# A change to a kernel

A Trainium2 kernel in raw Bass. Each change is traced through the code before it is run; then its result is given, and at the end why.

## The inputs

From the reference program:

~~~python
D_MODEL = 1024
BATCH = 1
SEQ = 512
DEPTH = 2
HEAD_DIM = 64
D_MIX = D_MODEL
M_HEADS = 4
M_CHUNK = 64
G_HEADS = 4
G_CHUNK = 64
CONV_K = 4
N_HEADS = 8
N_KV_HEADS = 2
N_GROUP = N_HEADS // N_KV_HEADS
CMP_BLOCK = 32
CMP_STRIDE = 16
CMP_HIDDEN = 256
SLC_BLOCK = 64
N_SELECTED = 16
WINDOW = 512
Q_BLOCK = 128
ROPE_THETA = 10000.0
D_FF = 2816
EPS = 1e-6
NEG = -1e30
BIG = 1e30
M_WIDTH = M_HEADS * HEAD_DIM
G_WIDTH = G_HEADS * HEAD_DIM
N_WIDTH = N_HEADS * HEAD_DIM
KV_WIDTH = N_KV_HEADS * HEAD_DIM
M_IN = 4 * M_WIDTH + 2 * M_HEADS
G_IN = 4 * G_WIDTH + 2 * G_HEADS
N_IN = N_WIDTH + 6 * KV_WIDTH + 3 * N_HEADS
IN_WIDTH = M_IN + G_IN + N_IN
kernel_name = 'hybrid_mlstm_gdn_nsa_macaron'
_drawn_inputs = setup_inputs
def setup_inputs(seed: int = 0) -> dict:
    key = jax.random.key(seed)
    ks = jax.random.split(key, 20)
    f32 = jnp.float32
    nrm = lambda k, shape, s: jax.random.normal(k, shape, f32) * s
    x = nrm(ks[0], (BATCH, SEQ, D_MODEL), 1.0)
    c = nrm(ks[1], (BATCH, D_MODEL), 1.0)
    ada_w = nrm(ks[2], (DEPTH, D_MODEL, 9 * D_MODEL), 0.5 * D_MODEL ** -0.5)
    ada_b = nrm(ks[3], (DEPTH, 9 * D_MODEL), 0.01)
    norm_w = 1.0 + nrm(ks[4], (DEPTH, 3, D_MODEL), 0.02)
    ffn_w_up = nrm(ks[5], (DEPTH, 2, D_MODEL, 2 * D_FF), D_MODEL ** -0.5)
    ffn_w_down = nrm(ks[6], (DEPTH, 2, D_FF, D_MODEL), D_FF ** -0.5)
    w_in = nrm(ks[7], (DEPTH, D_MODEL, IN_WIDTH), D_MODEL ** -0.5)
    w_out = nrm(ks[8], (DEPTH, D_MIX, D_MODEL), D_MIX ** -0.5)
    i_b = nrm(ks[9], (DEPTH, 1, M_HEADS), 0.01)
    f_b = 3.0 + nrm(ks[10], (DEPTH, 1, M_HEADS), 0.1)
    mlstm_gate_b = jnp.concatenate([i_b, f_b], axis=1)
    mlstm_norm_w = 1.0 + nrm(ks[11], (DEPTH, HEAD_DIM), 0.02)
    gdn_conv_w = nrm(ks[12], (DEPTH, CONV_K, 3 * G_WIDTH), CONV_K ** -0.5)
    gdn_a_log = jnp.log(jax.random.uniform(ks[13], (DEPTH, G_HEADS), f32, 1.0, 16.0))
    dt = jnp.exp(jax.random.uniform(ks[14], (DEPTH, G_HEADS), f32, math.log(1e-3), math.log(1e-1)))
    gdn_dt_bias = dt + jnp.log(-jnp.expm1(-dt))
    gdn_norm_w = 1.0 + nrm(ks[15], (DEPTH, HEAD_DIM), 0.02)
    nsa_qk_norm = 1.0 + nrm(ks[16], (DEPTH, 4, HEAD_DIM), 0.02)
    nsa_cmp_pos = nrm(ks[17], (DEPTH, 2, CMP_BLOCK, HEAD_DIM), 0.02)
    nsa_cmp_w1 = nrm(ks[18], (DEPTH, 2, CMP_BLOCK * HEAD_DIM, CMP_HIDDEN), (CMP_BLOCK * HEAD_DIM) ** -0.5)
    nsa_cmp_w2 = nrm(ks[19], (DEPTH, 2, CMP_HIDDEN, HEAD_DIM), CMP_HIDDEN ** -0.5)
    return {'x': x, 'c': c, 'ada_w': ada_w, 'ada_b': ada_b, 'norm_w': norm_w,
            'ffn_w_up': ffn_w_up, 'ffn_w_down': ffn_w_down, 'w_in': w_in, 'w_out': w_out,
            'mlstm_gate_b': mlstm_gate_b, 'mlstm_norm_w': mlstm_norm_w,
            'gdn_conv_w': gdn_conv_w, 'gdn_a_log': gdn_a_log, 'gdn_dt_bias': gdn_dt_bias,
            'gdn_norm_w': gdn_norm_w, 'nsa_qk_norm': nsa_qk_norm, 'nsa_cmp_pos': nsa_cmp_pos,
            'nsa_cmp_w1': nsa_cmp_w1, 'nsa_cmp_w2': nsa_cmp_w2}
def setup_inputs(seed=0):
    import zlib
    import numpy as np
    out = dict(_drawn_inputs(seed))
    spreads = {}
    factors = {'ada_b': 4.539,
     'norm_w': 5.795,
     'mlstm_norm_w': 58.288,
     'gdn_a_log': 2.956,
     'gdn_norm_w': 8.0,
     'nsa_qk_norm': 8.0,
     'nsa_cmp_pos': 8.0}
    for name, (base, spread) in spreads.items():
        noise = np.random.default_rng([zlib.crc32(name.encode()), seed]).standard_normal(out[name].shape)
        drawn = base * np.exp(spread * noise) if base else spread * noise
        out[name] = jnp.asarray(drawn.astype(out[name].dtype))
    for name, factor in factors.items():
        out[name] = (out[name] * factor).astype(out[name].dtype)
    return out
~~~

## The kernel

This version passes the check below. Parts that the changes do not touch are left out, as marked.

~~~python
from contextlib import ExitStack
import numpy as np
import concourse.bass as bass
# ... lines 4 to 9 stand in the diff
D_MODEL, SEQ, DEPTH = 1024, 512, 2
D_FF = 2816
HD = 64
KT = D_MODEL // P
TT = SEQ // P
FT = D_FF // P
EPS = 1e-6
NEG = -1e30
M_HEADS, G_HEADS, N_HEADS, N_KV = 4, 4, 8, 2
GROUP = N_HEADS // N_KV
# ... lines 20 to 32 left out
C_KWN = C_VS + KV_W
C_VWN = C_KWN + KV_W
C_NG = C_VWN + KV_W
TOK_W = C_NG + 3 * N_HEADS
N_PG = 8
PG = TOK_W // N_PG
N_CONV = 3 * G_HEADS * HD // P
# ... lines 40 to 51 stand in the diff
    CONST_W += _w
def constants():
    p, f = np.arange(P)[:, None], np.arange(P)[None, :]
    c = {}
    c["ident"] = (p == f)
    c["ones"] = np.ones((P, P))
    c["upper"] = (p <= f)
    c["decay_sel"] = np.concatenate([(p > f), -1.0 * (p <= f)], 1)
    c["ident2"] = np.concatenate([(p == f), (p == f)], 1)
    c["causal"] = np.concatenate([np.zeros((P, SEQ - P)), np.where(f <= p, 0.0, NEG)], 1)
# ... lines 62 to 66 left out
    half = HD // 2
# ... lines 68 to 86 left out
def at(t, i):
    dims = " ".join("xyz"[:len(t.shape) - 2])
    return t[:, bass.ds(i, 1)].rearrange(f"p a {dims} -> p (a {dims.split()[0]}) {' '.join(dims.split()[1:])}")
def dram(t, *idx):
    n = len(idx)
    v = t[tuple(bass.ds(i, 1) for i in idx)]
    lead = " ".join("abc"[:n])
    return v.rearrange(f"{lead} p n -> ({lead} p) n")
class Stage:
    def __init__(self, nc):
        self.nc, self.ctx, self.nums = nc, ExitStack(), []
    def __enter__(self):
        self.ctx.__enter__()
        return self
    def sem(self, name):
        s = self.ctx.enter_context(self.nc.semaphore(name, num=FIRST_SEM + len(self.nums)))
        self.nums.append(s.num)
# ... lines 104 to 111 stand in the diff
        return self.ctx.__exit__(*a)
def load_stage(nc, e, x_t, c_t, const):
    with Stage(nc) as st:
        loaded, = st.sems("loaded")
        with nc.Block() as block:
# ... lines 117 to 187 stand in the diff
        (self.squared, self.summed, self.rooted, self.scaled, self.ready) = st.sems(
            " ".join(f"{n}{tag}" for n in "squared sumsq_ready root_ready scaled h_ready".split()))
        self.rstd = st.sb("rstd" + tag, [P, SEQ])
        self.root = st.sb("root" + tag, [P, SEQ])
    def scalar(self, act):
        nc, e = self.nc, self.e
        for k in range(KT):
            nc.scalar.activation(e.h[:, k], e.x[:, k], ACT.Square).then_inc(self.squared, 1)
        act.wait_ge(self.summed, 1)
        nc.scalar.activation(self.root[:], e.bank[7][:], ACT.Sqrt, bias=e.eps[:, 0:1], scale=1.0 / D_MODEL).then_inc(self.rooted, 1)
        for k in range(KT):
            act.wait_ge(self.scaled, k + 1)
            nc.scalar.activation(e.h[:, k], e.h[:, k], ACT.Identity, scale=e.coef[:, self.sub, k:k + 1],
                                 bias=e.mod[:, 3 * self.sub * KT + k:3 * self.sub * KT + k + 1]).then_inc(self.ready, 1)
    def tensor(self, pe):
        for k in range(KT):
            pe.wait_ge(self.squared, k + 1)
            last = self.nc.tensor.matmul(self.e.bank[7][:], self.e.k("ones"), self.e.h[:, k], start=k == 0, stop=k == KT - 1)
        last.then_inc(self.summed, 1)
    def vector(self, dve):
        nc, e = self.nc, self.e
        dve.wait_ge(self.rooted, 1)
        nc.vector.reciprocal(self.rstd[:], self.root[:])
# ... lines 211 to 300 stand in the diff
        taps = st.sb("taps", [P, N_CONV, CONV_K])
        pad = st.sb("conv_pad", [P, 2, SEQ + CONV_K - 1])
        acc = st.sb("conv_acc", [P, 2, SEQ])
        with nc.Block() as block:
            @block.sync
            def _(sp):
                def load_tok(n, b):
                    sp.dma_start(wt[:, b].rearrange("p k n -> p (k n)"), dram(w_tok, L, n)).then_inc(tok_loaded[b], 16)
                def load_ch(n, b):
                    sp.dma_start(wc[:, b].rearrange("p k n -> p (k n)"), dram(w_conv, L, n)).then_inc(ch_loaded[b], 16)
                for b in range(2):
                    load_tok(b, b)
# ... lines 313 to 318 stand in the diff
                        load_tok(i * 2 + b, b)
                with sp.Fori(1, N_CONV // 2) as i:
# ... lines 321 to 326 stand in the diff
                pe.wait_ge(norm.ready, KT)
                with pe.Fori(0, N_PG // 2) as i:
                    for b in range(2):
                        pe.wait_ge(tok_loaded[b], i * 16 + 16)
                        for t in range(TT):
                            pe.wait_ge(odd_free if t % 2 else even_free, i * 4 + b * 2 + t // 2 + 1)
                            for k in range(KT):
                                last = nc.tensor.matmul(e.bank[t][:, 0:PG], e.h[:, k, t * P:(t + 1) * P], wt[:, b, k],
                                                        start=k == 0, stop=k == KT - 1)
                            last.then_inc(tok_ready, 1)
                with pe.Fori(0, N_CONV // 2) as i:
                    for b in range(2):
                        pe.wait_ge(ch_loaded[b], i * 16 + 16)
                        pe.wait_ge(padded, i * 2 + b + 1)
                        for k in range(KT):
                            last = nc.tensor.matmul(e.bank[4 + b][:], wc[:, b, k], e.h[:, k], start=k == 0, stop=k == KT - 1)
                        last.then_inc(ch_ready, 1)
            @block.scalar
            def _(act):
                act.sem_inc(even_free, 2)
                act.sem_inc(padded, 2)
                act.sem_inc(conv_out, 2)
                norm.scalar(act)
                with act.Fori(0, N_PG // 2) as i:
                    for b in range(2):
                        for t in (0, 2):
                            act.wait_ge(tok_ready, i * 8 + b * 4 + t + 1)
                            nc.scalar.activation(e.proj[:, t, bass.ds((i * 2 + b) * PG, PG)], e.bank[t][:, 0:PG],
                                                 ACT.Copy).then_inc(even_free, 1)
                act.wait_ge(pad_zero, 1)
                with act.Fori(0, N_CONV // 2) as i:
                    for b in range(2):
                        act.wait_ge(ch_ready, i * 2 + b + 1)
                        act.wait_ge(convolved, i * 2 + b + 1)
                        nc.scalar.activation(pad[:, b, CONV_K - 1:], e.bank[4 + b][:], ACT.Copy).then_inc(padded, 1)
                        act.wait_ge(convolved, i * 2 + b + 3)
                        nc.scalar.activation(at(e.conv, i * 2 + b), acc[:, b], ACT.Silu).then_inc(conv_out, 1)
            @block.vector
            def _(dve):
                dve.sem_inc(odd_free, 2)
                dve.sem_inc(convolved, 2)
                nc.vector.memset(pad[:, :, 0:CONV_K - 1], 0.0).then_inc(pad_zero, 1)
# ... lines 369 to 386 left out
def out_stage(nc, e, L, w_out):
    with Stage(nc) as st:
# ... lines 389 to 392 left out
        with nc.Block() as block:
            @block.sync
            def _(sp):
                for b in range(2):
                    sp.dma_start(wo[:, b].rearrange("p k n -> p (k n)"), dram(w_out, L, b)).then_inc(w_loaded[b], 16)
                with sp.Fori(1, KT // 2) as i:
                    for b in range(2):
                        sp.wait_ge(out_ready, i * 2 + b - 1)
                        sp.dma_start(wo[:, b].rearrange("p k n -> p (k n)"), dram(w_out, L, i * 2 + b)).then_inc(w_loaded[b], 16)
            @block.tensor
            def _(pe):
# ... lines 404 to 419 left out
            def _(act):
                for k in range(0, KT, 2):
                    act.wait_ge(turned, k + 1)
                    nc.scalar.activation(yt[:, k], e.bank[k % 4][:], ACT.Copy).then_inc(y_even, 1)
            @block.vector
            def _(dve):
# ... lines 426 to 429 left out
                with dve.Fori(0, KT // 2) as i:
                    for b in range(2):
                        dve.wait_ge(out_ready, i * 2 + b + 1)
                        xm = at(e.x, i * 2 + b)
# ... lines 434 to 437 left out
def mlstm_stage(nc, e, L, gate_b, head_norm_w):
    H = M_HEADS
    with Stage(nc) as st:
# ... lines 441 to 446 left out
        sb = lambda n, s: st.sb("m_" + n, s)
        gb = sb("gate_b", [P, 2 * H])
        nw = sb("norm_w", [P, 2 * HD])
# ... lines 450 to 471 left out
        with nc.Block() as block:
            @block.sync
            def _(sp):
                sp.dma_start(gb[:], dram(gate_b, L).broadcast_to([P, 2 * H])).then_inc(small, 16)
                sp.dma_start(nw[:], dram(head_norm_w, L).broadcast_to([P, 2 * HD])).then_inc(small, 16)
            @block.gpsimd
            def _(pool):
# ... lines 479 to 502 left out
            def _(act):
# ... lines 504 to 528 left out
            def _(pe):
# ... lines 530 to 538 left out
                nc.tensor.matmul(e.bank[0][:, TT * H:2 * TT * H], e.k("ones"), lf[:], start=True, stop=True).then_inc(cum_ready, 1)
                pe.wait_ge(cum_out, 1)
                with pe.Fori(0, H) as h:
# ... lines 542 to 552 left out
                    def turn(i):
# ... lines 554 to 577 left out
            def _(dve):
# ... lines 579 to 654 left out
def delta_stage(nc, e, L, g_decay, head_norm_w):
    H = G_HEADS
    W = H * P
    with Stage(nc) as st:
# ... lines 659 to 666 left out
        sb = lambda n, s: st.sb("g_" + n, s)
        gd = sb("decay", [P, 2 * H])
        nw = sb("norm_w", [P, 2 * HD])
# ... lines 670 to 673 left out
        raw = sb("raw", [P, 3 * H, HD])
# ... lines 675 to 699 left out
        with nc.Block() as block:
            @block.sync
            def _(sp):
                sp.dma_start(gd[:], dram(g_decay, L).broadcast_to([P, 2 * H])).then_inc(small, 16)
                sp.dma_start(nw[:], dram(head_norm_w, L).broadcast_to([P, 2 * HD])).then_inc(small, 16)
            @block.gpsimd
            def _(pool):
                pool.wait_ge(prepared, TT)
                for n in range(LEVELS):
                    for c in range(TT):
                        pool.wait_ge(t1_ready, n * TT + c)
                        m = e.k("levels")[:, n * P:(n + 1) * P].unsqueeze(1)
                        nc.gpsimd.tensor_tensor(h4(am[:, c]), h4(aT[:, c]), m.broadcast_to([P, H, P]), ALU.mult).then_inc(masked, 1)
            @block.scalar
            def _(act):
# ... lines 715 to 754 left out
            def _(pe):
# ... lines 756 to 788 left out
                with pe.Fori(0, LEVELS) as n:
# ... lines 790 to 796 left out
                    def join(c):
                        pe.wait_ge(t1_out, n * TT + c + 1)
                        if c >= 2:
                            pe.wait_ge(inverted, n * TT + c - 1)
                        for h in range(H):
                            hs = slice(h * P, (h + 1) * P)
                            mm(h4(e.bank[2 + 2 * (c % 2)][:])[:, h], t1[:, c, hs], xT[:, c, hs], start=True, stop=True)
                            last = mm(h4(e.bank[3 + 2 * (c % 2)][:])[:, h], xT[:, c, hs], t1[:, c, hs], start=True, stop=True)
                        last.then_inc(dx_ready, 1)
# ... lines 806 to 841 left out
            def _(dve):
# ... lines 843 to 857 left out
                with dve.Fori(0, TT) as c:
# ... lines 859 to 885 left out
                    col = lambda t: t[:, bass.ds(c, 1)].rearrange("p a h n -> p (a h) n")
# ... lines 887 to 941 left out
def nsa_stage(nc, e, L, qk_norm, cmp_pos, cmp_w1, cmp_w2):
    NQ, NK = N_HEADS, 2 * N_KV
    NH = NQ + NK
    NC = N_CMP
    PAIRS = CMP_BLOCK // 2
    HT = CMP_HIDDEN // P
    with Stage(nc) as st:
# ... lines 949 to 956 left out
        sb = lambda n, s: st.sb("n_" + n, s)
# ... lines 958 to 969 left out
        ks, kr = sb("kc_ss", [NC, N_KV]), sb("kc_rs", [NC, N_KV])
# ... lines 971 to 985 left out
        half = HD // 2
# ... lines 987 to 997 left out
        with nc.Block() as block:
            @block.sync
            def _(sp):
                sp.dma_start(qw[:].rearrange("p a d -> p (a d)"), dram(qk_norm, L).broadcast_to([P, 4 * HD])).then_inc(small, 16)
                sp.dma_start(pos[:].rearrange("p a b -> p (a b)"), dram(cmp_pos, L)).then_inc(small, 16)
                sp.dma_start(w1[:].rearrange("p a b c -> p (a b c)"), dram(cmp_w1, L)).then_inc(w1_loaded, 16)
                sp.dma_start(w2[:].rearrange("p a b c -> p (a b c)"), dram(cmp_w2, L)).then_inc(w2_loaded, 16)
            @block.gpsimd
            def _(pool):
                nc.gpsimd.memset(vcb[:], 0.0).then_inc(blk_zero, 1)
                nc.gpsimd.memset(cp[:], 0.0).then_inc(blk_zero, 1)
                pool.wait_ge(qk_out_v, NH // 2)
                pool.wait_ge(qk_out_a, NH // 2)
                with pool.Fori(0, GROUP) as g:
                    pool.wait_ge(score_ready, g * 16)
                    nc.gpsimd.tensor_copy(qs[:], qT[:].rearrange("p (k g) s -> p k g s", k=N_KV)[:, :, bass.ds(g, 1)].rearrange("p k a s -> p k (a s)")).then_inc(q_copied, 1)
            @block.scalar
            def _(act):
# ... lines 1016 to 1050 left out
            def _(pe):
# ... lines 1052 to 1104 left out
                with pe.Fori(0, GROUP) as g:
# ... lines 1106 to 1112 left out
                    def turn(j, t):
# ... lines 1114 to 1146 left out
            def _(dve):
# ... lines 1148 to 1246 left out
                with dve.Fori(0, GROUP) as g:
                    def mask_max(j):
                        for t in range(TT):
# ... lines 1250 to 1253 left out
                            v.tensor_tensor_reduce(sm[:, j % 2, t, 0:n], e.bank[t][:, 0:n], causal[:, SEQ - n:], 1.0, -3.0e38,
                                                   ALU.add, ALU.max, mx[:, j % 2, t:t + 1]).then_inc(masked, 1)
                        dve.drain()
                        v.tensor_scalar(nm[:, j % 2], mx[:, j % 2], -SCALE, None, ALU.mult).then_inc(max_ready, 1)
                    def finish(j):
# ... lines 1259 to 1266 left out
                        gate = ng[:, :, bass.ds((br + 1) * NQ + kv * GROUP + g, 1)].rearrange("p t a -> p (t a)")
# ... lines 1268 to 1273 left out
                        v.tensor_tensor(yh, yh, om[:], ALU.add).then_inc(combined, 1)
# ... lines 1275 to 1282 left out
def store_stage(nc, e, out):
    with Stage(nc) as st:
        stored, = st.sems("stored")
        with nc.Block() as block:
            @block.sync
            def _(sp):
                sp.dma_start(out, e.x[:].rearrange("p k n -> p (k n)")).then_inc(stored, 16)
                sp.wait_ge(stored, 16)
def decoder_kernel(nc, x_t, c_t, const, ada_w, ada_b, norm_w, w_up, w_down, w_tok, w_conv, conv_w, w_out,
                   m_gate_b, head_norm_w, g_decay, qk_norm, cmp_pos, cmp_w1, cmp_w2, out):
    with ExitStack() as ctx:
        def sb(name, shape):
            return ctx.enter_context(nc.sbuf_tensor(name, shape, F32))
        e = Env()
# ... lines 1297 to 1321 stand in the diff
        *lead, K, N = w.shape
        v = w.reshape(*lead, K // P, P, N // n, n)
        d = len(lead)
        return v.transpose(*range(d), d + 2, d + 1, d, d + 3).reshape(*lead, N // n, P, K // P * n)
    def cols(v):
        *lead, K = v.shape
        return np.moveaxis(v.reshape(*lead, K // P, P), -1, -2)
    o = {}
# ... lines 1330 to 1341 stand in the diff
    tok_cols = np.concatenate([w[:, :, :m_in], w[:, :, m_in + 3 * g_w:]], 2)
    o["w_tok"] = kpn(tok_cols, PG)
    o["w_conv"] = kpn(conv_cols, P)
    o["conv_w"] = a["gdn_conv_w"].transpose(0, 2, 1).reshape(DEPTH, N_CONV, P, CONV_K).transpose(0, 2, 1, 3).reshape(DEPTH, P, -1)
    o["w_out"] = kpn(a["w_out"], P)
    o["m_gate_b"] = a["mlstm_gate_b"].reshape(DEPTH, 1, -1)
    o["head_norm_w"] = np.stack([a["mlstm_norm_w"], a["gdn_norm_w"]], 1).reshape(DEPTH, 1, -1)
    o["g_decay"] = np.concatenate([a["gdn_a_log"], a["gdn_dt_bias"]], 1).reshape(DEPTH, 1, -1)
    o["qk_norm"] = a["nsa_qk_norm"].reshape(DEPTH, 1, -1)
# ... lines 1351 to 1366 left out
~~~

## The check

Each version is built for the chip and then run in the instruction-level simulator with its race detector on. The run must end, and the outputs must be finite and agree with the reference within bounds. A version can fail by a data race, a semaphore race, a deadlock, NaN or inf, wrong values, a read of memory that it has not written, or a refusal by the build. The simulator fills memory that was never written with NaN and refuses most reads of bytes that still belong to an earlier tile.

## Change 1, to the kernel above

~~~diff
--- before.py
+++ after.py
@@ -4,6 +4,7 @@
 import concourse.mybir as mybir
 from concourse.alu_op_type import AluOpType as ALU
 F32 = mybir.dt.float32
+F32R = mybir.dt.float32r
 ACT = mybir.ActivationFunctionType
 AX = mybir.AxisListType
 P = 128
@@ -40,12 +41,14 @@
 CONV_K = 4
 FIRST_SEM = 110
 LEVELS = 6
-ADA_CH = 18
-ADA_SLOTS = 3
+ADA_SLOTS = 4
+ADA_HEAD = 2 * KT
+ADA_UP, ADA_DOWN = 4, 3
 CONST_PARTS = [("ident", P), ("ones", P), ("upper", P), ("decay_sel", 2 * P), ("ident2", 2 * P),
                ("causal", SEQ), ("causal_t", P), ("level0", P), ("levels", LEVELS * P),
                ("cos", TT * HD), ("sin", TT * HD), ("cmp_cos", HD), ("cmp_sin", HD),
                ("cmp_mask", TT * N_CMP), ("cmp_any", TT)]
+BASE_W = 2 * P
 CONST_AT, CONST_W = {}, 0
 for _n, _w in CONST_PARTS:
     CONST_AT[_n] = (CONST_W, _w)
@@ -104,8 +107,8 @@
         return s
     def sems(self, names):
         return [self.sem(n) for n in names.split()]
-    def sb(self, name, shape):
-        return self.ctx.enter_context(self.nc.sbuf_tensor(name, shape, F32))
+    def sb(self, name, shape, dtype=F32):
+        return self.ctx.enter_context(self.nc.sbuf_tensor(name, shape, dtype))
     def __exit__(self, *a):
         if a[0] is None:
             self.nc.all_engine_barrier(sems_to_clear=range(min(self.nums), max(self.nums) + 1))
@@ -117,71 +120,105 @@
             @block.sync
             def _(sp):
                 sp.dma_start(e.x[:], x_t).then_inc(loaded, 16)
-                sp.dma_start(e.const[:], const).then_inc(loaded, 16)
+                sp.dma_start(e.base[:], const[:, 0:BASE_W]).then_inc(loaded, 16)
                 sp.dma_start(e.c[:], c_t).then_inc(loaded, 16)
                 sp.wait_ge(loaded, 48)
             @block.vector
             def _(dve):
                 nc.vector.memset(e.eps[:], EPS)
-def ada_stage(nc, e, L, tag, ada_w, ada_b, norm_w):
+def mod_tile(nc, dve, acc, w, csil):
+    nc.vector.tensor_scalar(acc, w[:, 0], csil[:, 0:1], None, ALU.mult)
+    for k in range(1, KT):
+        dve.drain()
+        last = nc.vector.scalar_tensor_tensor(acc, w[:, k], csil[:, k:k + 1], acc, ALU.mult, ALU.add)
+    return last
+def ada_stage(nc, e, L, ada_w, ada_b, norm_w):
     with Stage(nc) as st:
-        loaded = [st.sem(f"ada_loaded{b}{tag}") for b in range(ADA_SLOTS)]
-        small, c_ready, acc_ready, acc_free, summed, mod_ready, chain = st.sems(
-            " ".join(f"{n}{tag}" for n in "ada_small c_ready acc_ready acc_free summed mod_ready ada_chain".split()))
-        w = st.sb("ada_w_sb", [P, ADA_SLOTS, KT, 512])
-        acc = st.sb("ada_acc", [P, ADA_SLOTS, 512])
-        bias = st.sb("ada_bias", [P, 9 * KT])
-        nw = st.sb("norm_w_sb", [P, 3 * KT])
-        mod, csil = e.mod, e.csil
-        cols = e.bank[0]
+        small, c_ready = st.sems("ada_small c_ready")
+        loaded = [st.sem(f"ada_loaded{b}") for b in range(ADA_SLOTS)]
+        acc_ready, acc_free = st.sems("ada_acc_ready ada_acc_free")
+        w = st.sb("ada_w_sb", [P, ADA_SLOTS, 2, KT, P])
+        acc = st.sb("ada_acc", [P, ADA_SLOTS, P])
+        N = ADA_HEAD
         with nc.Block() as block:
             @block.sync
             def _(sp):
-                sp.dma_start(bias[:], dram(ada_b, L)).then_inc(small, 16)
-                sp.dma_start(nw[:], dram(norm_w, L)).then_inc(small, 16)
-                with sp.Fori(0, ADA_CH // ADA_SLOTS) as i:
-                    for b in range(ADA_SLOTS):
-                        sp.wait_ge(acc_ready, i * ADA_SLOTS + b + 1)
-                        sp.dma_start(w[:, b].rearrange("p k n -> p (k n)"),
-                                     dram(ada_w, L, i * ADA_SLOTS + b)).then_inc(loaded[b], 16)
+                sp.dma_start(e.mod_b[:], dram(ada_b, L)).then_inc(small, 16)
+                sp.dma_start(e.nw[:], dram(norm_w, L)).then_inc(small, 16)
+                for n in range(0, N, 2):
+                    b = (n // 2) % ADA_SLOTS
+                    if n // 2 >= ADA_SLOTS:
+                        sp.wait_ge(acc_ready, n - 2 * ADA_SLOTS + 2)
+                    sp.dma_start(w[:, b].rearrange("p t k n -> p t (k n)"),
+                                 ada_w[bass.ds(L, 1), n:n + 2].rearrange("a t p n -> p (a t) n")).then_inc(loaded[b], 16)
             @block.scalar
             def _(act):
-                nc.scalar.activation(csil[:], e.c[:], ACT.Silu).then_inc(c_ready, 1)
+                nc.scalar.activation(e.csil[:], e.c[:], ACT.Silu).then_inc(c_ready, 1)
             @block.vector
             def _(dve):
-                dve.sem_inc(acc_ready, ADA_SLOTS)
                 dve.wait_ge(c_ready, 1)
-                with dve.Fori(0, ADA_CH // ADA_SLOTS) as i:
-                    for b in range(ADA_SLOTS):
-                        dve.wait_ge(loaded[b], i * 16 + 16)
-                        dve.wait_ge(acc_free, i * ADA_SLOTS + b + 1)
-                        nc.vector.tensor_scalar(acc[:, b], w[:, b, 0], csil[:, 0:1], None, ALU.mult)
-                        for k in range(1, KT):
-                            dve.drain()
-                            last = nc.vector.scalar_tensor_tensor(acc[:, b], w[:, b, k], csil[:, k:k + 1], acc[:, b],
-                                                                  ALU.mult, ALU.add)
-                        last.then_inc(acc_ready, 1)
+                for n in range(N):
+                    b = (n // 2) % ADA_SLOTS
+                    dve.wait_ge(loaded[b], (n // 2 // ADA_SLOTS) * 16 + 16)
+                    if n >= ADA_SLOTS:
+                        dve.wait_ge(acc_free, n - ADA_SLOTS + 1)
+                    mod_tile(nc, dve, acc[:, n % ADA_SLOTS], w[:, b, n % 2], e.csil).then_inc(acc_ready, 1)
                 dve.wait_ge(small, 32)
-                dve.wait_ge(summed, 1)
-                nc.vector.tensor_tensor(mod[:], cols[:, 0:9 * KT], bias[:], ALU.add)
-                dve.drain()
-                for s in range(3):
-                    v = mod[:, (3 * s + 1) * KT:(3 * s + 2) * KT]
-                    nc.vector.scalar_tensor_tensor(e.coef[:, s], v, 1.0, nw[:, s * KT:(s + 1) * KT], ALU.add, ALU.mult)
-                    g = mod[:, (3 * s + 2) * KT:(3 * s + 3) * KT]
-                    nc.vector.tensor_scalar(e.gate[:, s], g, 1.0 if s == 1 else 0.5, None, ALU.mult)
+                dve.wait_ge(acc_free, N)
+                nc.vector.tensor_tensor(e.mod[:, 0:N], e.bank[0][:, 0:N], e.mod_b[:, 0:N], ALU.add)
+                dve.drain()
+                nc.vector.scalar_tensor_tensor(e.coef[:, 0], e.mod[:, KT:2 * KT], 1.0, e.nw[:, 0:KT], ALU.add, ALU.mult)
             @block.tensor
             def _(pe):
-                pe.sem_inc(acc_free, ADA_SLOTS)
-                with pe.Fori(0, ADA_CH // ADA_SLOTS) as i:
-                    for b in range(ADA_SLOTS):
-                        pe.wait_ge(acc_ready, i * ADA_SLOTS + b + 1 + ADA_SLOTS)
-                        for m in range(4):
-                            last = nc.tensor.matmul(cols[:, bass.ds((i * ADA_SLOTS + b) * 4 + m, 1)],
-                                                    acc[:, b, m * P:(m + 1) * P], e.k("ones")[:, 0:1],
-                                                    start=True, stop=True)
-                        last.then_inc(acc_free, 1)
-                pe.drain().then_inc(summed, 1)
+                for n in range(N):
+                    pe.wait_ge(acc_ready, n + 1)
+                    nc.tensor.matmul(e.bank[0][:, n:n + 1], acc[:, n % ADA_SLOTS], e.k("ones")[:, 0:1],
+                                     start=True, stop=True).then_inc(acc_free, 1)
+class SplitNorm:
+    def __init__(self, nc, e, st, sub, tag, scratch):
+        self.nc, self.e, self.sub = nc, e, sub
+        (self.squared, self.summed, self.rooted, self.scaled, self.high, self.full, self.ready) = st.sems(
+            " ".join(f"{n}{tag}" for n in "squared sumsq_ready root_ready scaled h_hi_ready h_full_ready h_ready".split()))
+        self.root, self.rstd = scratch
+        self.hi = st.sb("h_hi" + tag, [P, KT, SEQ], F32R)
+        self.lo = st.sb("h_lo" + tag, [P, KT, SEQ], F32R)
+    def affine(self, k):
+        return self.e.coef[:, self.sub, k:k + 1], self.e.mod[:, 3 * self.sub * KT + k:3 * self.sub * KT + k + 1]
+    def scalar(self, act):
+        nc, e = self.nc, self.e
+        for k in range(KT):
+            nc.scalar.activation(e.h[:, k], e.x[:, k], ACT.Square).then_inc(self.squared, 1)
+        act.wait_ge(self.summed, 1)
+        nc.scalar.activation(self.root, e.bank[7][:], ACT.Sqrt, bias=e.eps[:, 0:1], scale=1.0 / D_MODEL).then_inc(self.rooted, 1)
+        for k in range(KT):
+            act.wait_ge(self.scaled, k + 1)
+            coef, shift = self.affine(k)
+            nc.scalar.activation(self.hi[:, k], e.h[:, k], ACT.Identity, scale=coef, bias=shift).then_inc(self.high, 1)
+    def gpsimd(self, pool):
+        for k in range(KT):
+            pool.wait_ge(self.high, k + 1)
+            coef, shift = self.affine(k)
+            self.nc.gpsimd.tensor_scalar(self.e.h[:, k], self.e.h[:, k], coef, shift, ALU.mult, ALU.add).then_inc(self.full, 1)
+    def tensor(self, pe):
+        for k in range(KT):
+            pe.wait_ge(self.squared, k + 1)
+            last = self.nc.tensor.matmul(self.e.bank[7][:], self.e.k("ones"), self.e.h[:, k], start=k == 0, stop=k == KT - 1)
+        last.then_inc(self.summed, 1)
+    def vector(self, dve):
+        nc, e = self.nc, self.e
+        dve.wait_ge(self.rooted, 1)
+        nc.vector.reciprocal(self.rstd, self.root)
+        dve.drain()
+        for k in range(KT + 1):
+            if k < KT:
+                nc.vector.tensor_tensor(e.h[:, k], e.x[:, k], self.rstd, ALU.mult).then_inc(self.scaled, 1)
+            if k:
+                dve.wait_ge(self.full, k)
+                nc.vector.tensor_tensor(self.lo[:, k - 1], e.h[:, k - 1], self.hi[:, k - 1].bitcast(F32), ALU.subtract).then_inc(self.ready, 1)
+def product(nc, out, w_hi, w_lo, x_hi, x_lo, first, last):
+    nc.tensor.matmul(out, w_hi, x_hi, start=first, stop=False)
+    nc.tensor.matmul(out, w_hi, x_lo, start=False, stop=False)
+    return nc.tensor.matmul(out, w_lo, x_hi, start=False, stop=last)
 class Norm:
     def __init__(self, nc, e, st, sub, tag):
         self.nc, self.e, self.sub = nc, e, sub
@@ -211,90 +248,235 @@
         dve.drain()
         for k in range(KT):
             nc.vector.tensor_tensor(e.h[:, k], e.x[:, k], self.rstd[:], ALU.mult).then_inc(self.scaled, 1)
-def ffn_stage(nc, e, L, which, w_up, w_down):
+def ffn_stage(nc, e, L, which, w_up, w_down, ada_w):
     sub, tag = 2 * which, f"_f{which}"
     names = lambda text: " ".join(n + tag for n in text.split())
+    FH = FT // 2
+    ada = which == 0
+    UP, DOWN = FT // 2, KT // 2
+    MOD_REST = 9 * KT - ADA_HEAD
+    assert UP * ADA_UP + DOWN * ADA_DOWN == MOD_REST
     with Stage(nc) as st:
-        up_loaded = [st.sem(f"up_loaded{b}{tag}") for b in range(2)]
-        down_loaded = [st.sem(f"down_loaded{b}{tag}") for b in range(2)]
-        gate_ready, up_ready, silu_ready, hidden_ready, down_ready, down_free = st.sems(
-            names("gate_ready up_ready silu_ready hidden_ready down_ready down_free"))
-        norm = Norm(nc, e, st, sub, tag)
-        hidden = st.sb("hidden" + tag, [P, FT, SEQ])
-        wu = st.sb("w_up_sb" + tag, [P, 2, KT, 2, P])
-        wd = st.sb("w_down_sb" + tag, [P, 2, FT, P])
+        raw_loaded = [st.sem(f"raw_loaded{b}{tag}") for b in range(2)]
+        (high_ready, split_ready, gate_ready, up_ready, silu_ready, product_ready, hidden_high, hidden_ready,
+         down_high, down_split, half_ready, down_ready) = st.sems(
+            names("high_ready split_ready gate_ready up_ready silu_ready product_ready hidden_high hidden_ready "
+                  "down_high down_split half_ready down_ready"))
+        down_free = st.sem("down_free" + tag)
+        if ada:
+            mod_loaded = [st.sem(f"mod_loaded{b}") for b in range(ADA_SLOTS)]
+            mod_acc, mod_sums = st.sems("mod_acc mod_sums")
+            acc = st.sb("mod_acc_sb", [P, ADA_SLOTS, P])
         sg = st.sb("silu_sb" + tag, [P, 2, SEQ])
+        norm = SplitNorm(nc, e, st, sub, tag, (sg[:, 0], sg[:, 1]))
+        prod = st.sb("product_sb" + tag, [P, 2, SEQ])
+        hid_hi = st.sb("hidden_hi" + tag, [P, FT, SEQ], F32R)
+        hid_lo = st.sb("hidden_lo" + tag, [P, FT, SEQ], F32R)
+        raw = st.sb("w_raw" + tag, [P, 2, FH * P])
+        parts = st.sb("w_parts" + tag, [P, 4 * 2 * KT * P], F32R)
+        up = parts[:].rearrange("p (b s h n) -> p b s h n", b=2, s=2, h=2)
+        down = parts[:, 0:4 * FH * P].rearrange("p (b h n) -> p b h n", b=2, h=2)
+        aw = e.h[:].rearrange("p k n -> p (k n)").rearrange("p (b k m) -> p b k m", b=ADA_SLOTS, k=KT)
         with nc.Block() as block:
             @block.sync
             def _(sp):
                 def load_up(n, b):
-                    sp.dma_start(wu[:, b].rearrange("p k g m -> p (k g m)"), dram(w_up, L * 2 + which, n)).then_inc(up_loaded[b], 16)
-                def load_down(m, b):
-                    sp.dma_start(wd[:, b].rearrange("p f m -> p (f m)"), dram(w_down, L * 2 + which, m)).then_inc(down_loaded[b], 16)
-                for b in range(2):
-                    load_up(b, b)
-                with sp.Fori(1, FT // 2) as i:
-                    for b in range(2):
-                        sp.wait_ge(up_ready, i * 2 + b - 1)
-                        load_up(i * 2 + b, b)
-                for b in range(2):
-                    load_down(b, b)
-                with sp.Fori(1, KT // 2) as i:
-                    for b in range(2):
-                        sp.wait_ge(down_ready, i * 2 + b - 1)
-                        load_down(i * 2 + b, b)
+                    sp.dma_start(raw[:, b, 0:KT * P], dram(w_up, L * 2 + which, n)).then_inc(raw_loaded[b], 16)
+                def load_down(n, b):
+                    sp.dma_start(raw[:, b], dram(w_down, L * 2 + which, n)).then_inc(raw_loaded[b], 16)
+                def load_mod(n, b):
+                    sp.dma_start(aw[:, b].rearrange("p k m -> p (k m)"), dram(ada_w, L, n + ADA_HEAD)).then_inc(mod_loaded[b], 16)
+                for q in range(2):
+                    load_up(q, q)
+                for q in range(2):
+                    sp.wait_ge(split_ready, q + 1)
+                    load_up(2 + q, q)
+                if ada:
+                    sp.wait_ge(norm.ready, KT)
+                    for b in range(ADA_SLOTS):
+                        load_mod(b, b)
+                with sp.Fori(1, UP) as i:
+                    for q in range(4):
+                        sp.wait_ge(split_ready, i * 4 + q - 1)
+                        load_up(i * 4 + q, q % 2)
+                        if ada:
+                            sp.wait_ge(mod_acc, (i - 1) * ADA_UP + q + 1)
+                            load_mod(i * ADA_UP + q, q)
+                for q in range(2):
+                    sp.wait_ge(split_ready, 4 * UP - 1 + q)
+                    load_down(q, q)
+                for q in range(2):
+                    sp.wait_ge(down_split, q + 1)
+                    load_down(2 + q, q)
+                if ada:
+                    for q in range(ADA_DOWN):
+                        sp.wait_ge(mod_acc, UP * ADA_UP - ADA_UP + q + 1)
+                        load_mod(UP * ADA_UP + q, q)
+                with sp.Fori(1, DOWN) as i:
+                    for q in range(4):
+                        sp.wait_ge(down_split, i * 4 + q - 1)
+                        load_down(i * 4 + q, q % 2)
+                        if ada and q < ADA_DOWN:
+                            sp.wait_ge(mod_acc, UP * ADA_UP + (i - 1) * ADA_DOWN + q + 1)
+                            load_mod(UP * ADA_UP + i * ADA_DOWN + q, q)
+            @block.gpsimd
+            def _(pool):
+                norm.gpsimd(pool)
             @block.tensor
             def _(pe):
+                def mod_sum(bank, col, n, s):
+                    pe.wait_ge(mod_acc, n + 1)
+                    nc.tensor.matmul(bank[:, bass.ds(col, 1)], acc[:, s], e.k("ones")[:, 0:1],
+                                     start=True, stop=True).then_inc(mod_sums, 1)
+                pe.sem_inc(gate_ready, 2)
+                pe.sem_inc(up_ready, 2)
+                if ada:
+                    pe.sem_inc(mod_sums, ADA_SLOTS)
                 norm.tensor(pe)
-                pe.wait_ge(norm.ready, KT)
-                with pe.Fori(0, FT // 2) as i:
+                with pe.Fori(0, UP) as i:
                     for b in range(2):
-                        pe.wait_ge(up_loaded[b], i * 16 + 16)
-                        pe.wait_ge(hidden_ready, i * 2 + b + 1)
+                        n = i * 2 + b
+                        pe.wait_ge(product_ready, n + 1)
                         for side, done in ((0, gate_ready), (1, up_ready)):
+                            pe.wait_ge(split_ready, n * 2 + side + 1)
                             for k in range(KT):
-                                last = nc.tensor.matmul(e.bank[2 * b + side][:], wu[:, b, k, side], e.h[:, k],
-                                                        start=k == 0, stop=k == KT - 1)
+                                if b == 0 and side == 0:
+                                    pe.wait_ge(norm.ready, k + 1)
+                                ks = slice(k * P, (k + 1) * P)
+                                last = product(nc, e.bank[2 * b + side][:], up[:, b, side, 0, ks], up[:, b, side, 1, ks],
+                                               norm.hi[:, k], norm.lo[:, k], k == 0, k == KT - 1)
                             last.then_inc(done, 1)
-                pe.wait_ge(hidden_ready, FT + 2)
-                with pe.Fori(0, KT // 2) as i:
+                        if ada:
+                            for q in (2 * b, 2 * b + 1):
+                                mod_sum(e.bank[6], i * ADA_UP + q, i * ADA_UP + q, q)
+                with pe.Fori(0, DOWN) as i:
                     for b in range(2):
-                        pe.wait_ge(down_loaded[b], i * 16 + 16)
-                        pe.wait_ge(down_free, i * 2 + b + 1)
-                        for f in range(FT):
-                            last = nc.tensor.matmul(e.bank[4 + b][:], wd[:, b, f], hidden[:, f],
-                                                    start=f == 0, stop=f == FT - 1)
-                        last.then_inc(down_ready, 1)
+                        m = i * 2 + b
+                        pe.wait_ge(down_free, m + 1)
+                        for half in range(2):
+                            pe.wait_ge(down_split, m * 2 + half + 1)
+                            pe.wait_ge(hidden_ready, (half + 1) * FH)
+                            for f in range(FH):
+                                fs, ff = slice(f * P, (f + 1) * P), half * FH + f
+                                last = product(nc, e.bank[4 + b][:], down[:, half, 0, fs], down[:, half, 1, fs],
+                                               hid_hi[:, ff], hid_lo[:, ff], ff == 0, ff == FT - 1)
+                            last.then_inc(down_ready if half else half_ready, 1)
+                    if ada:
+                        for q in range(ADA_DOWN):
+                            mod_sum(e.bank[7], i * ADA_DOWN + q, i * ADA_DOWN + q + UP * ADA_UP, q)
             @block.scalar
             def _(act):
                 norm.scalar(act)
-                with act.Fori(0, FT // 2) as i:
-                    for b in range(2):
-                        act.wait_ge(gate_ready, i * 2 + b + 1)
-                        act.wait_ge(hidden_ready, i * 2 + b + 1)
-                        nc.scalar.activation(sg[:, b], e.bank[2 * b][:], ACT.Silu).then_inc(silu_ready, 1)
+                def round_up(n, b):
+                    for side, used in ((0, gate_ready), (1, up_ready)):
+                        act.wait_ge(raw_loaded[side], n * 16 + 16)
+                        act.wait_ge(used, n + 1)
+                        nc.scalar.activation(up[:, b, side, 0], raw[:, side, 0:KT * P], ACT.Copy).then_inc(high_ready, 1)
+                def silu(n, b, hi):
+                    act.wait_ge(gate_ready, n + 1 + 2)
+                    act.wait_ge(product_ready, n + 1)
+                    nc.scalar.activation(sg[:, b], e.bank[2 * b][:], ACT.Silu).then_inc(silu_ready, 1)
+                    act.wait_ge(product_ready, n + 1 + 2)
+                    nc.scalar.activation(hi, prod[:, b], ACT.Copy).then_inc(hidden_high, 1)
+                def round_down(n, half, m):
+                    act.wait_ge(raw_loaded[half], (m + FT + 1) * 16)
+                    act.wait_ge(down_ready if half else half_ready, m)
+                    nc.scalar.activation(down[:, half, 0], raw[:, half], ACT.Copy).then_inc(down_high, 1)
+                act.sem_inc(hidden_high, 2)
+                round_up(0, 0)
+                with act.Fori(0, UP - 1) as i:
+                    round_up(i * 2 + 1, 1)
+                    silu(i * 2, 0, at(hid_hi, i * 2))
+                    round_up(i * 2 + 2, 0)
+                    silu(i * 2 + 1, 1, at(hid_hi, i * 2 + 1))
+                round_up(FT - 1, 1)
+                for b in range(2):
+                    silu(FT - 2 + b, b, hid_hi[:, FT - 2 + b])
+                act.wait_ge(up_ready, FT + 2)
+                with act.Fori(0, KT) as m:
+                    for half in range(2):
+                        round_down(m * 2 + half, half, m)
             @block.vector
             def _(dve):
-                dve.sem_inc(hidden_ready, 2)
+                dve.sem_inc(product_ready, 2)
                 dve.sem_inc(down_free, 2)
                 norm.vector(dve)
-                with dve.Fori(0, FT // 2) as i:
+                v = nc.vector
+                def split_up(n, b):
+                    for side in range(2):
+                        dve.wait_ge(high_ready, n * 2 + side + 1)
+                        v.tensor_tensor(up[:, b, side, 1], raw[:, side, 0:KT * P], up[:, b, side, 0].bitcast(F32), ALU.subtract).then_inc(split_ready, 1)
+                def hidden(n, b, hi, lo):
+                    dve.wait_ge(up_ready, n + 1 + 2)
+                    dve.wait_ge(silu_ready, n + 1)
+                    dve.wait_ge(hidden_high, n + 1)
+                    v.tensor_tensor(prod[:, b], e.bank[2 * b + 1][:], sg[:, b], ALU.mult).then_inc(product_ready, 1)
+                    dve.wait_ge(hidden_high, n + 1 + 2)
+                    v.tensor_tensor(lo, prod[:, b], hi.bitcast(F32), ALU.subtract).then_inc(hidden_ready, 1)
+                def mod(n, s, turn):
+                    if ada:
+                        dve.wait_ge(mod_loaded[s], turn * 16 + 16)
+                        dve.wait_ge(mod_sums, n + 1)
+                        mod_tile(nc, dve, acc[:, s], aw[:, s], e.csil).then_inc(mod_acc, 1)
+                def split_down(n, half):
+                    dve.wait_ge(down_high, n + 1)
+                    v.tensor_tensor(down[:, half, 1], raw[:, half], down[:, half, 0].bitcast(F32), ALU.subtract).then_inc(down_split, 1)
+                def add_to_x(m, b, xm, gate):
+                    dve.wait_ge(down_ready, m + 1)
+                    v.scalar_tensor_tensor(xm, e.bank[4 + b][:], gate, xm, ALU.mult, ALU.add).then_inc(down_free, 1)
+                split_up(0, 0)
+                with dve.Fori(0, UP - 1) as i:
                     for b in range(2):
-                        dve.wait_ge(up_ready, i * 2 + b + 1)
-                        dve.wait_ge(silu_ready, i * 2 + b + 1)
-                        nc.vector.tensor_tensor(at(hidden, i * 2 + b), e.bank[2 * b + 1][:], sg[:, b], ALU.mult).then_inc(hidden_ready, 1)
-                with dve.Fori(0, KT // 2) as i:
+                        n = i * 2 + b
+                        split_up(n + 1, 1 - b)
+                        for q in (2 * b, 2 * b + 1):
+                            mod(i * ADA_UP + q, q, i)
+                        hidden(n, b, at(hid_hi, n), at(hid_lo, n))
+                split_up(FT - 1, 1)
+                for b in range(2):
+                    for q in (2 * b, 2 * b + 1):
+                        mod((UP - 1) * ADA_UP + q, q, UP - 1)
+                    n = FT - 2 + b
+                    hidden(n, b, hid_hi[:, n], hid_lo[:, n])
+                if ada:
+                    done = UP * ADA_UP
+                    dve.wait_ge(mod_sums, done + ADA_SLOTS)
+                    v.tensor_tensor(e.mod[:, ADA_HEAD:ADA_HEAD + done], e.bank[6][:, 0:done], e.mod_b[:, ADA_HEAD:ADA_HEAD + done], ALU.add)
+                    dve.drain()
+                    v.tensor_scalar(e.gate[:, 0], e.mod[:, 2 * KT:3 * KT], 0.5, None, ALU.mult)
+                    dve.drain()
+                for half in range(2):
+                    split_down(half, half)
+                with dve.Fori(0, DOWN - 1) as i:
                     for b in range(2):
-                        dve.wait_ge(down_ready, i * 2 + b + 1)
-                        xm = at(e.x, i * 2 + b)
-                        nc.vector.scalar_tensor_tensor(xm, e.bank[4 + b][:], e.gate[:, sub, bass.ds(i * 2 + b, 1)], xm,
-                                                       ALU.mult, ALU.add).then_inc(down_free, 1)
-def proj_stage(nc, e, L, w_tok, w_conv, conv_w):
+                        m = i * 2 + b
+                        split_down(m * 2 + 2, 0)
+                        add_to_x(m, b, at(e.x, m), e.gate[:, sub, bass.ds(m, 1)])
+                        split_down(m * 2 + 3, 1)
+                    for q in range(ADA_DOWN):
+                        mod(i * ADA_DOWN + q + UP * ADA_UP + 1, q, i + UP)
+                m = KT - 2
+                split_down(m * 2 + 2, 0)
+                add_to_x(m, 0, e.x[:, m], e.gate[:, sub, m:m + 1])
+                split_down(m * 2 + 3, 1)
+                for q in range(ADA_DOWN):
+                    mod((DOWN - 1) * ADA_DOWN + q + UP * ADA_UP + 1, q, DOWN - 1 + UP)
+                add_to_x(KT - 1, 1, e.x[:, KT - 1], e.gate[:, sub, KT - 1:KT])
+                if ada:
+                    done = UP * ADA_UP
+                    dve.wait_ge(mod_sums, MOD_REST + ADA_SLOTS)
+                    v.tensor_tensor(e.mod[:, ADA_HEAD + done:], e.bank[7][:, 0:MOD_REST - done], e.mod_b[:, ADA_HEAD + done:], ALU.add)
+                    dve.drain()
+                    for s in (1, 2):
+                        vec = lambda j: e.mod[:, (3 * s + j) * KT:(3 * s + j + 1) * KT]
+                        v.scalar_tensor_tensor(e.coef[:, s], vec(1), 1.0, e.nw[:, s * KT:(s + 1) * KT], ALU.add, ALU.mult)
+                        v.tensor_scalar(e.gate[:, s], vec(2), 1.0 if s == 1 else 0.5, None, ALU.mult)
+def proj_stage(nc, e, L, const, w_tok, w_conv, conv_w):
     with Stage(nc) as st:
         tok_loaded = [st.sem(f"tok_loaded{b}") for b in range(2)]
         ch_loaded = [st.sem(f"ch_loaded{b}") for b in range(2)]
-        small, tok_ready, even_free, odd_free, ch_ready, padded, convolved, conv_out, pad_zero = st.sems(
-            "taps_loaded tok_ready even_free odd_free ch_ready padded convolved conv_out pad_zero")
+        const_loaded, small, tok_ready, even_free, odd_free, ch_ready, padded, convolved, conv_out, pad_zero = st.sems(
+            "const_loaded taps_loaded tok_ready even_free odd_free ch_ready padded convolved conv_out pad_zero")
         norm = Norm(nc, e, st, 1, "_p")
         wt = st.sb("w_tok_sb", [P, 2, KT, PG])
         wc = st.sb("w_conv_sb", [P, 2, KT, P])
@@ -313,6 +495,7 @@
                 sp.dma_start(taps[:].rearrange("p n k -> p (n k)"), dram(conv_w, L)).then_inc(small, 16)
                 for b in range(2):
                     load_ch(b, b)
+                sp.dma_start(e.const[:], const[:, BASE_W:]).then_inc(const_loaded, 16)
                 with sp.Fori(1, N_PG // 2) as i:
                     for b in range(2):
                         sp.wait_ge(tok_ready, (i * 2 + b - 1) * TT)
@@ -321,6 +504,7 @@
                     for b in range(2):
                         sp.wait_ge(ch_ready, i * 2 + b - 1)
                         load_ch(i * 2 + b, b)
+                sp.wait_ge(const_loaded, 16)
             @block.tensor
             def _(pe):
                 norm.tensor(pe)
@@ -1297,25 +1481,30 @@
         e.x = sb("x", [P, KT, SEQ])
         e.h = sb("h", [P, KT, SEQ])
         e.y = e.h[:].rearrange("p k n -> p (k n)").rearrange("p (t n) -> p t n", t=TT)
-        e.const = sb("const", [P, CONST_W])
-        e.k = lambda n: e.const[:, CONST_AT[n][0]:CONST_AT[n][0] + CONST_AT[n][1]]
+        e.base = sb("const_base", [P, BASE_W])
+        def const_part(name):
+            start, width = CONST_AT[name]
+            return e.base[:, start:start + width] if start < BASE_W else e.const[:, start - BASE_W:start - BASE_W + width]
+        e.k = const_part
         e.c, e.csil = sb("c", [P, KT]), sb("c_silu", [P, KT])
         e.mod, e.coef, e.gate = sb("mod", [P, 9 * KT]), sb("coef", [P, 3, KT]), sb("gate", [P, 3, KT])
+        e.mod_b, e.nw = sb("mod_bias", [P, 9 * KT]), sb("norm_w_sb", [P, 3 * KT])
         e.eps = sb("eps", [P, 1])
         e.bank = [ctx.enter_context(nc.psum_tensor(f"bank{i}", [P, 512], F32)) for i in range(8)]
         load_stage(nc, e, x_t, c_t, const)
         with nc.Fori(0, DEPTH) as L:
-            ada_stage(nc, e, L, "", ada_w, ada_b, norm_w)
-            ffn_stage(nc, e, L, 0, w_up, w_down)
+            ada_stage(nc, e, L, ada_w, ada_b, norm_w)
+            ffn_stage(nc, e, L, 0, w_up, w_down, ada_w)
             with ExitStack() as mix:
                 e.proj = mix.enter_context(nc.sbuf_tensor("proj", [P, TT, TOK_W], F32))
+                e.const = mix.enter_context(nc.sbuf_tensor("const_sb", [P, CONST_W - BASE_W], F32))
                 e.conv = mix.enter_context(nc.sbuf_tensor("conv", [P, N_CONV, SEQ], F32))
-                proj_stage(nc, e, L, w_tok, w_conv, conv_w)
+                proj_stage(nc, e, L, const, w_tok, w_conv, conv_w)
                 mlstm_stage(nc, e, L, m_gate_b, head_norm_w)
                 delta_stage(nc, e, L, g_decay, head_norm_w)
                 nsa_stage(nc, e, L, qk_norm, cmp_pos, cmp_w1, cmp_w2)
             out_stage(nc, e, L, w_out)
-            ffn_stage(nc, e, L, 1, w_up, w_down)
+            ffn_stage(nc, e, L, 1, w_up, w_down, ada_w)
         store_stage(nc, e, out)
 def laid_out(a):
     def kpn(w, n):
@@ -1330,12 +1519,13 @@
     o["x_t"] = a["x"][0].T.reshape(KT, P, SEQ).transpose(1, 0, 2).reshape(P, -1)
     o["c_t"] = cols(a["c"][0])
     o["const"] = constants()
-    o["ada_w"] = kpn(a["ada_w"], 512)
+    o["ada_w"] = kpn(a["ada_w"], P)
     o["ada_b"] = cols(a["ada_b"])
     o["norm_w"] = cols(a["norm_w"].reshape(DEPTH, 3 * D_MODEL))
     up = a["ffn_w_up"].reshape(2 * DEPTH, KT, P, 2, FT, P)
-    o["w_up"] = up.transpose(0, 4, 2, 1, 3, 5).reshape(2 * DEPTH, FT, P, -1)
-    o["w_down"] = kpn(a["ffn_w_down"].reshape(2 * DEPTH, D_FF, D_MODEL), P)
+    o["w_up"] = up.transpose(0, 4, 3, 2, 1, 5).reshape(2 * DEPTH, 2 * FT, P, -1)
+    down = a["ffn_w_down"].reshape(2 * DEPTH, 2, FT // 2, P, KT, P)
+    o["w_down"] = down.transpose(0, 4, 1, 3, 2, 5).reshape(2 * DEPTH, 2 * KT, P, -1)
     w = a["w_in"]
     m_in, g_w = 4 * M_W + 2 * M_HEADS, G_HEADS * HD
     conv_cols = w[:, :, m_in:m_in + 3 * g_w]
~~~

### Trace

1. The diff, hunk by hunk:
 - Header: `F32R`; `ADA_SLOTS` 4, `ADA_HEAD` 16, `ADA_UP, ADA_DOWN = 4, 3`, `BASE_W` 256; `Stage.sb` takes a dtype.
 - `load_stage`: only the first 256 constant columns, into `e.base`.
 - `ada_stage`: 16 modulation tiles, bank 0, semaphores `ada_loaded*`, `ada_acc_ready`, `ada_acc_free`.
 - `SplitNorm`: `hi`/`lo` in F32R, pool rewrites `e.h`; scratch is `sg`.
 - `ffn_stage`: hi/lo weight splits in `parts`, staging in `raw` (2 slots), 56 modulation tiles through `e.h` (`aw`), sums in banks 6 and 7; SP, PE, ACT and DVE streams rewritten.
 - `proj_stage`: loads the rest of the constants, semaphore `const_loaded`.
 - `decoder_kernel`: `e.const` moves into the mix scope; `e.mod_b`, `e.nw` persist.
 - `laid_out`: `ada_w`, `w_up`, `w_down` re-tiled.

2. Space in the first `ffn_stage`, bytes per partition. `x` and `h` 32768; `hi`, `lo` 32768; `hid_hi`, `hid_lo` 2 x 45056 = 90112; `raw` 11264; `parts` 32768; `sg`, `prod` 8192; `acc` 2048; `base` 1024. Sum 210944. The small tensors (c 32, csil 32, mod 288, coef 96, gate 96, mod_b 288, nw 96, eps 4) add 932, giving 211876. The Trainium skill's SBUF page gives about 208 KiB usable, so about 1,000 bytes remain. It fits, narrowly; small padding is tolerable.

3. Constants. `ident` and `ones` fill columns 0 to 255, so `e.k("ones")` in the ada and ffn stages reads `e.base`, loaded under `sp.wait_ge(loaded, 48)`. The rest lands in `e.const` before `sp.wait_ge(const_loaded, 16)` and the stage barrier. The constant names used in `out_stage` are left out. No fault shows.

4. `ada_stage`. DMA n=8 reuses slot 0 and waits `acc_ready` >= 8-8+2 = 2, so tiles 0 and 1 are consumed. DVE at n=8 waits `loaded[0]` >= 32; at n=4 it waits `acc_free` >= 1, which frees acc slot 0. At n=15 it waits 12. PE waits `acc_ready` n+1. The read of bank 0 waits `acc_free` >= 16, and PE matmuls complete in order. `coef[:, 0]` follows a drain. This closes.

5. `SplitNorm`. For tile k: DVE writes `e.h[:, k]` (`scaled`), ACT writes `hi` (`high`), pool rewrites `e.h[:, k]` (`full`), DVE subtracts (`ready`). DVE at k=1 issues `scaled` 2 and waits `full` >= 1, which needs only `scaled` 1. No cycle. The matmul operands are all F32R, written as F32R by ACT and DVE. The scratch `sg` is overwritten by `silu(0)` only after `gate_ready`, which follows `norm.ready`.

6. Up phase, SP against DVE. SP loads tiles 0 to 3, then modulation tiles 0 to 3 after `norm.ready` reaches 8, so `e.h` is no longer needed. At i=1: tile 4 (`split_ready` >= 3), mod 4 (`mod_acc` >= 1), tile 5 (>= 4), mod 5 (>= 2), tile 6 (>= 5), mod 6 (>= 3), tile 7 (>= 6), mod 7 (>= 4). DVE runs split tiles 2,3; mods 0,1; hidden 0; split tiles 4,5; mods 2,3; hidden 1; split 6,7. Could an interleaved mod load hold back a weight that DVE needs? Between tiles 4 and 5 SP needs `mod_acc` >= 1, and mod 0 comes before split 4. Between tiles 6 and 7 it needs >= 3, and mod 2 comes before split 6. It closes because mods are issued inside the b loop.

7. Up phase, remaining waits. `gate_ready`, `up_ready` start at 2: `round_up(2,0)` waits 3, meaning tile 0 multiplied. PE tile n waits `product_ready` >= n+1 with 2 preset, so product n-2 is done. `silu(0)` waits `product_ready` >= 3, met by `hidden(0)`, which itself needs `hidden_high` >= 1 (preset 2). Last trip: ACT rounds 21, then silus 20 and 21; DVE splits 21, mods 40,41, hidden 20, mods 42,43, hidden 21. PE's last sums bring `mod_sums` to 4+44 = 48, the value DVE waits for. At this point `mod_acc` is 44. The phase completes.

8. Down phase, start. SP waits `split_ready` >= 43 and 44, then loads down tiles 0 and 1. DVE does `split_down(0,0)` and `split_down(1,1)` after ACT's `round_down`, which wait `raw_loaded[half]` >= (0+22+1)*16 = 368: 22 up loads plus one. `down_split` reaches 2, so SP loads tiles 2 and 3. Then SP waits `mod_acc` >= 41, 42, 43, already met, and loads mods 44, 45, 46 into slots 0 to 2.

9. Down phase, SP's loop at i=1. q=0: `sp.wait_ge(down_split, i * 4 + q - 1)` needs 3; tile 4 is loaded into slot 0. Then `sp.wait_ge(mod_acc, UP * ADA_UP + (i - 1) * ADA_DOWN + q + 1)` needs 44+0+0+1 = 45. Only after that does q=1 load tile 5. The question is whether DVE performs its 45th mod before it needs tile 5.

10. DVE's loop at i=0. For b=0, m=0: `split_down(2, 0)`, `add_to_x(0)`, `split_down(3, 1)`. For b=1, m=1: `split_down(4, 0)`, `add_to_x(1)`, `split_down(5, 1)`. Only after the b loop comes `for q in range(ADA_DOWN): mod(...)`, whose first call consumes mod 44 and raises `mod_acc` to 45.

11. Following the values. `split_down(2)`: ACT needs `half_ready` >= 1, given by PE after `down_split` 1 and `hidden_ready` >= 11; met. `split_down(3)`: `down_ready` >= 1; met. `down_split` is 4. Tile 4 is loaded once `down_split` passes 3, so `split_down(4)` completes after `half_ready` 2, and `add_to_x(1)` after `down_ready` 2. `split_down(5, 1)` waits `down_high` >= 6. ACT's sixth `round_down` has half 1, m=2, and waits `raw_loaded[1]` >= (2+22+1)*16 = 400. Slot 1 has had 22 up loads, tile 1 and tile 3: 24*16 = 384. The missing 16 is tile 5's load.

12. SP cannot issue tile 5, since it is parked on `mod_acc` >= 45. No other engine increments `mod_acc`; its only increment is in DVE's `mod`. No spare mod exists: 40 in the up loop plus 4 after it make 44. PE also stops, in its m=2 half 1, on `down_split` >= 6. The cycle is SP (`mod_acc`) -> DVE (`down_high`) -> ACT (`raw_loaded[1]`) -> SP.

13. Could the `+1` in the mod argument rescue it? `mod(45, 0, 11)` changes only the `mod_sums` wait, to 46 with 48 present; its place after `split_down(5)` is unchanged. The call is also guarded by `if ada`, true for the first feed-forward, so the hang is met in layer 0.

14. Remaining places. The host layouts agree: `w_up` tile 2n+side, `w_down` tile 2m+half, 1024 and 1408 columns. `down` aliases `up` in `parts`, guarded by `act.wait_ge(up_ready, FT + 2)`. Banks 4 to 7 are ordered by `down_free` and `mod_sums`.

15. Weighing. The space margin is slim but positive, and no race shows ahead of the down phase. The circular wait in steps 9 to 12 depends on program order alone and holds on every schedule, in the first layer's first feed-forward. The forecast is a deadlock.

Verdict before the run: it deadlocks (chance of passing: 3 in 100).

### Result

The version deadlocked.

~~~text
DeadlockException: Deadlock detected!
simulate(): machine quiescent with 6 timeline(s) still parked — deadlock:
  Core 0: DVE waits for ACT, ACT waits for SP, SP waits for DVE.
  The program has branches, so an instruction said to be still to come may never run.
  Core 0: DVE is stuck at I-1644 (TensorTensor, kernel.py:423): down_high_f0 (Sem120) is 5 and must be >= 6. ACT I-1309 (Activation, kernel.py:384) adds 1 on each pass of its loop, and ACT is stuck in that loop at I-1311; 1 more instruction would add to it.
  Core 0: ACT is stuck at I-1311 (EventSemaphore, just before kernel.py:384): raw_loaded1_f0 (Sem111) is 384 and must be >= 400. SP I-512 (DMACopy, kernel.py:284) adds 16 on each pass of its loop, and SP is stuck in that loop at I-5661; 7 more instructions would add to it.
  Core 0: SP is stuck at I-5661 (FusedRegOps, just before kernel.py:288): mod_acc (Sem129) is 44 and must be >= 45. DVE I-1393 (TensorScalarPtr, kernel.py:133) adds 1 on each pass of its loop, and DVE is stuck in that loop at I-1644; 13 more instructions would add to it.
  Core 0: PE is stuck at I-5679 (FusedRegOps, just before kernel.py:329): mod_acc (Sem129) is 44 and must be >= 45. DVE I-1393 (TensorScalarPtr, kernel.py:133) adds 1 on each pass of its loop, and DVE is stuck in that loop at I-1644; 13 more instructions would add to it.
  ... the rest is left out
~~~

## Trying a fix

Steps 9 to 12 found this fault: DVE lacks `down_high` 6 (5), ACT lacks `raw_loaded1` 400 (384), SP lacks `mod_acc` 45 (44). SP must issue a trip's four down tiles before its modulation waits, matching DVE's order; the up loop already matches.

~~~diff
--- before.py
+++ after.py
@@ -317,5 +317,6 @@
                         sp.wait_ge(down_split, i * 4 + q - 1)
                         load_down(i * 4 + q, q % 2)
-                        if ada and q < ADA_DOWN:
+                    if ada:
+                        for q in range(ADA_DOWN):
                             sp.wait_ge(mod_acc, UP * ADA_UP + (i - 1) * ADA_DOWN + q + 1)
                             load_mod(UP * ADA_UP + i * ADA_DOWN + q, q)
~~~

At trip i, SP's last tile wait is `down_split` >= 4i+2, which DVE reaches before the mods of its trip i-1; those mods then satisfy SP's three `mod_acc` waits. Trips 1 to 3 still load tiles 4 to 15 and mods 47 to 55, with every slot guard kept and no space added. The risk is a hidden fault in the later stages or a value outside the bounds; the counts traced here close, so a pass is likely. Chance of passing: 86 in 100.

The patched version passed the check.

The pass confirms that the whole kernel now ends within bounds in the simulator, hidden later stages included; the patched version was not run on a chip. The patch cures the fault: every wait and load stays, only SP's order changes. It gives up issuing a trip's modulation loads between its weight tiles, in the down phase only. The word "must" before the patch asks too much: of trip i's four tiles only 4i and 4i+1 have to come before its `mod_acc` waits, because DVE splits tiles 4i+2 and 4i+3 after the mods of its trip i-1. The up loop's interleaving matches DVE and needs no mending.

## Why change 1 failed

The rule comes from the code: an in-order stream stops at an unmet wait, so a load queued behind that wait must not be needed for the wait to be met. Before the change SP's down loop carried one stream, each load waiting only on `down_ready`. A chip would hang too (not run); the Trainium skill's hang page lists unsatisfiable semaphore waits as a cause.

The trace in hindsight. Steps 9 to 12 decided it, on the order of SP's and DVE's streams.

Step 12 is false on PE: "in its m=2 half 1, on `down_split` >= 6". PE's i=0 trip ends with three `mod_sum` calls, and the message parks it at the first, n=44; it never reaches m=2.

Step 5 is false in "The matmul operands are all F32R": `SplitNorm.tensor` multiplies `e.k("ones")` by `e.h`, both F32.

The failing run had already settled that the space of step 2 suffices and that the up phase of steps 6 and 7 completes. Step 3 rested on left-out lines for `out_stage`; the patched version ran through that stage and passed.

To carry over. When a change interleaves two load streams in one engine's in-order instruction stream, check that the consumer releases each stream's slots before it needs the next load queued behind that release's wait.
